# A change to a kernel

A Trainium2 kernel in raw Bass. Each change is traced through the code before it is run; then its result is given, and at the end why.

## The inputs

From the reference program:

~~~python
D_MODEL = 1024
BATCH = 1
SEQ = 256
DEPTH = 1
CHUNK = 64
N_HEADS = 8
HEAD_DIM = 64
ATTN_WIDTH = N_HEADS * HEAD_DIM
N_IDX_HEADS = 4
IDX_DIM = 64
TOPK_MAX = 256
Q_BLOCK = 128
POOL_WINDOWS = (2, 4, 8, 16)
N_POOL_GROUPS = 4
POOL_WIDTH = 512
POOL_GROUP = POOL_WIDTH // N_POOL_GROUPS
N_BRANCHES = 2
PEER_HEADS = 8
PEER_QDIM = 128
PEER_HALF = PEER_QDIM // 2
N_KEYS = 128
N_EXPERTS = N_KEYS * N_KEYS
PEER_TOPK = 16
TOKEN_BLOCK = 128
EPS = 1e-6
IN_SIZES = (ATTN_WIDTH, HEAD_DIM, HEAD_DIM, N_IDX_HEADS * IDX_DIM, IDX_DIM, N_IDX_HEADS, POOL_WIDTH, N_BRANCHES * D_MODEL)
IN_WIDTH = sum(IN_SIZES)
DEPTH_2 = 2
N_MIXERS = 2
N_A = (DEPTH_2 + 1) // N_MIXERS
N_B = DEPTH_2 // N_MIXERS
S5_WIDTH = D_MODEL
S5_GROUP = 16
S5_GROUPS = S5_WIDTH // S5_GROUP
S5_STATE = 64
S5_CHUNK = 128
S5_DT_MIN = 1e-3
S5_DT_MAX = 1e-1
HEAD_DIM_2 = D_MODEL // N_HEADS
ATTN_WIDTH_2 = N_HEADS * HEAD_DIM_2
MOBA_BLOCK = 256
MOBA_TOPK = 3
ROPE_THETA = 500000.0
ROT_DIM = HEAD_DIM_2 // 4
def setup_inputs(seed=0):
    out = dict(first_inputs(seed))
    for name, value in second_inputs(seed + 1).items():
        if name != "x":
            out[name + "_2"] = value
    return out
def setup_inputs(seed=0):
    import zlib
    import numpy as np
    out = dict(_drawn_inputs(seed))
    spreads = {}
    factors = {'g_norm1': 2.914,
     'g_q': 8.0,
     'g_k': 8.0,
     'g_ik': 4.483,
     'ffn_norm_2': 3.695,
     'mix_norm_2': 6.15,
     's5_a_re_2': 8.0,
     's5_b_re_2': 3.077,
     's5_b_im_2': 3.013,
     's5_c_re_2': 3.144,
     's5_c_im_2': 3.063,
     'moba_q_norm_2': 8.0,
     'moba_k_norm_2': 8.0}
    for name, (base, spread) in spreads.items():
        noise = np.random.default_rng([zlib.crc32(name.encode()), seed]).standard_normal(out[name].shape)
        drawn = base * np.exp(spread * noise) if base else spread * noise
        out[name] = __import__('jax').numpy.asarray(drawn.astype(out[name].dtype))
    for name, factor in factors.items():
        out[name] = (out[name] * factor).astype(out[name].dtype)
    return out
~~~

## The kernel

This version passes the check below. Parts that the changes do not touch are left out, as marked.

~~~python
from contextlib import ExitStack
import numpy as np
import concourse.bass as bass
from concourse import mybir
F32 = mybir.dt.float32
F32R = mybir.dt.float32r
U32 = mybir.dt.uint32
ALU = mybir.AluOpType
ACT = mybir.ActivationFunctionType
AX_X = mybir.AxisListType.X
P = 128
D = 1024
DC = D // P
T = 256
TT = T // P
# ... lines 16 to 18 left out
NH, HD = 8, 64
# ... lines 20 to 30 left out
FF = 2816
FU = FF // P
SG, SP_, SN = 64, 64, 16
NPAIR = SG // 2
HALF = T // 2
MH, MD = 8, 128
ROT = MD // 8
NS = 4
SLOT = 3072
ADW = 768
# ... lines 41 to 67 left out
PLAN = unit_plan()
UNIT = {(name, i): u for u, (name, i, _) in enumerate(PLAN)}
TWO_CHUNKS = ("tz", "zg", "up", "pq", "s5in", "glu")
HALVES = {}
for _name, _i, _ in PLAN:
    if _name in TWO_CHUNKS:
        HALVES[(_name, _i)] = len(HALVES)
SPLIT = {}
for _name, _i, _ in PLAN:
    if _name in ("s5in", "qkv"):
        SPLIT[(_name, _i)] = len(SPLIT)
# ... lines 79 to 91 left out
def build(nc, a, out):
    ctx = ExitStack()
    with ctx:
        def sb(name, shape, dt=F32):
            return ctx.enter_context(nc.sbuf_tensor(name, shape, dt))
        def sem(name):
            return ctx.enter_context(nc.semaphore(name))
        ring = sb("ring", [P, NS, SLOT])
        X = sb("X", [P, TT, D])
        XN = sb("XN", [P, TT, D])
        hT_at = nc.sbuf_base
        hT = sb("hT", [P, DC, T])
        ident = sb("ident", [P, P])
        zeros = sb("zeros", [P, P])
        ones = sb("ones", [P, P])
# ... lines 107 to 109 left out
        ada = sb("ada", [P, 6, DC])
        A1 = sb("A1", [P, DC])
        stat = sb("stat", [P, 16])
# ... lines 113 to 118 stand in the diff
        base = [base_lo[:, 0, :, :], base_lo[:, 1, :, :], base_hi[:, 0, :, :], base_hi[:, 1, :, :]]
# ... lines 120 to 123 left out
        h_hi = split_at("h_hi", [P, DC, T], hT_at)
        h_lo = split_at("h_lo", [P, DC, T], arena_at + 4 * 14336)
        gu_hi = split_at("gu_hi", [P, 2, 2 * D], arena_at + 4 * 16384)
        gu_lo = split_at("gu_lo", [P, 2, 2 * D], arena_at + 4 * 20480)
# ... lines 128 to 131 left out
        def part(at, *shape):
            n = int(np.prod(shape))
            v = arena[:, at:at + n]
            if len(shape) == 2:
                v = v.rearrange("p (a b) -> p a b", b=shape[1])
            if len(shape) == 3:
                v = v.rearrange("p (a b c) -> p a b c", b=shape[1], c=shape[2])
            return v
        brow = part(0, 4, D)
# ... lines 141 to 158 left out
        mixT = part(24904, DC, T)
# ... lines 160 to 166 left out
        def acc(r):
            if r >= 6:
                return XN[:, r - 6, 0:ADW]
            return acc4[:, (0, 1, 2, 0, 1, 3)[r], :]
# ... lines 171 to 177 left out
        BROW = [(2, 512, 768)] + [(r, lo, lo + 384) for r in range(3, 8) for lo in (0, 384)]
# ... lines 179 to 201 left out
        qkv = part(0, TT, 24, MD)
        msq = part(6144, 2, 16, MD)
        mrt = part(10240, 4, TT * 16, ROT)
        mqT = part(12288, MH, T)
# ... lines 206 to 212 stand in the diff
# ... lines 213 to 236 left out
        PB = [ctx.enter_context(nc.psum_tensor(f"PB{b}", [P, 512], F32)) for b in range(8)]
        x_here = sem("x_here")
# ... lines 239 to 242 left out
        ada_used, g2_full, a2_ready = sem("ada_used"), sem("g2_full"), sem("a2_ready")
        sk_here = sem("sk_here")
        c_here = sem("c_here")
        w_here = [sem(f"w_here{s}") for s in range(NS)]
        unit_done = sem("unit_done")
        half_done = sem("half_done")
        ident_ready = sem("ident_ready")
        dve_link, act_link, pool_link = sem("dve_link"), sem("act_link"), sem("pool_link")
# ... lines 251 to 257 stand in the diff
# ... lines 258 to 262 left out
        pt_full, pt_act, pt_dve = sem("pt_full"), sem("pt_act"), sem("pt_dve")
# ... lines 264 to 267 left out
        x_done = sem("x_done")
# ... lines 269 to 273 left out
        gu_done, silu_done, a_done = sem("gu_done"), sem("silu_done"), sem("a_done")
        pw_hi_done, pw_lo_done = sem("pw_hi_done"), sem("pw_lo_done")
# ... lines 276 to 282 stand in the diff
# ... lines 283 to 287 left out
        stored = sem("stored")
        def col(name):
            return cols[:, COLS[name][0]:COLS[name][1]]
        def w_chunk(u, c, k, kn=DC):
            o = (c * kn + k) * P
            return ring[:, u % NS, o:o + P]
        ffn_base = [UNIT[(f"ffn{f}", 0)] for f in range(4)]
# ... lines 295 to 300 stand in the diff
# ... lines 301 to 361 left out
# ... lines 362 to 399 stand in the diff
                    here(u)
                    for c in range(2):
                        banks_free(2 * i + c)
                        for k in range(DC):
                            mm = pe.matmul(PB[c][:, 0:T], lhsT=w_chunk(u, c, k), rhs=src[:, k, :],
# ... lines 405 to 412 stand in the diff
                        banks_free(2 * i + c)
                        for k in range(DC):
                            o = (c * DC + k) * P
                            for m, (w, h) in enumerate(products):
# ... lines 417 to 426 stand in the diff
                            for n in range(2):
# ... lines 428 to 433 stand in the diff
# ... lines 434 to 483 left out
            for t in range(TT):
                S = (t + 1) * P
# ... lines 486 to 489 left out
# ... lines 490 to 501 stand in the diff
                                       lhsT=col("g2")[:, 4 * m + j:4 * m + j + 1].broadcast_to([P, P]),
                                       rhs=ident[:, :], start=True, stop=True)
                    mm.then_inc(g2_full, 1)
            def logits(t):
                S = (t + 1) * P
# ... lines 507 to 529 left out
            for t in range(TT):
                Lt = (L, L1)[t]
                pe.wait_ge(p_ready, t + 1)
                for s in range(t + 1):
                    if t + s > 0:
# ... lines 535 to 541 stand in the diff
                                              ident[:, :])
                        mm.then_inc(pt_full, 1)
# ... lines 544 to 553 left out
            for i in range(4):
                u = UNIT[("up", i)]
                here(u)
                for c in range(2):
                    dc = 2 * i + c
                    if dc >= 2:
                        pe.wait_ge(mixT_done, dc - 1)
                    for b, src in enumerate((yat, ypT)):
                        for k in range(4):
                            mm = pe.matmul(PB[c][:, b * T:(b + 1) * T], lhsT=w_chunk(u, c, 4 * b + k),
# ... lines 564 to 570 stand in the diff
# ... lines 571 to 578 left out
            for i in range(4):
                u = UNIT[("pq", i)]
                here(u)
                for c in range(2):
# ... lines 583 to 588 left out
                    mm.then_inc(half_done if c == 0 else unit_done, 1)
# ... lines 590 to 592 left out
# ... lines 593 to 600 stand in the diff
# ... lines 601 to 604 left out
            def ffn(f):
                n, u0, a0 = N_FFN[f], ffn_base[f], FU * f
                def gate_up(j, i=0):
                    pe.wait_ge(gu_lo_done, i * NS + (a0 + j + 1))
                    pe.wait_ge(a_done, i * NS + (a0 + j + 1))
                    for b in range(2):
                        for k in range(DC):
                            o = (b * DC + k) * P
                            for m, (w, h) in enumerate(products):
                                mm = pe.matmul(PB[j % 2][:, b * T:(b + 1) * T], lhsT=w[:, j % 2, o:o + P],
                                               rhs=h[:, k, :], start=(k == 0 and m == 0),
                                               stop=(k == DC - 1 and m == 2))
                    mm.then_inc(gu_done, 1)
                def down(j, i=0, stop=False):
                    pe.wait_ge(a_done, i * NS + (a0 + j + 3))
                    pe.wait_ge(dn_lo_done, i * NS + (a0 + j + 1))
                    for t in range(TT):
                        for h in range(2):
                            for m, (x, w) in enumerate(((a_hi, dn_hi), (a_hi, dn_lo), (a_lo, dn_hi))):
# ... lines 624 to 637 stand in the diff
                        down(j, i)
                for j in range(LOOPS * NS, FU):
                    if j + 1 < FU:
# ... lines 641 to 649 stand in the diff
# ... lines 650 to 687 left out
# ... lines 688 to 710 stand in the diff
# ... lines 711 to 720 left out
            for t in range(TT):
                S = (t + 1) * P
# ... lines 723 to 752 left out
        def _(dve):
            v = nc.vector
            count = Count()
            def tell(ins, s):
                ins.then_inc(s, 1)
                dve.wait_ge(s, count.up(s))
            def note(ins, s):
                ins.then_inc(s, 1)
                count.up(s)
            def link(ins):
                tell(ins, dve_link)
            def newton(r, root, var, tmp_, s):
                link(v.reciprocal(r, root))
                link(v.tensor_tensor(tmp_, r, r, ALU.mult))
# ... lines 767 to 811 stand in the diff
                v.tensor_tensor(gu_lo[:, p % 2, :], ring[:, UNIT[(name, i)] % NS, 0:2 * D],
                                gu_hi[:, p % 2, :].bitcast(F32), ALU.subtract).then_inc(pw_lo_done, 1)
# ... lines 814 to 934 left out
            for t in range(TT):
                S = (t + 1) * P
# ... lines 937 to 943 left out
                for r in range(TOPK // 8):
                    link(v.max(top8[:, :], sc0))
# ... lines 946 to 952 stand in the diff
                    tell(v.scalar_tensor_tensor(out=row, in0=row, scalar=1.0, in1=PB[6 + m][:, :], op0=ALU.add,
                                                op1=ALU.mult), a2_ready)
# ... lines 955 to 966 left out
            for t in range(TT):
                S = (t + 1) * P
# ... lines 969 to 984 left out
            for dc in range(DC):
                i, c = dc // 2, dc % 2
                if c == 0:
                    dve.wait_ge(half_done, HALVES[("up", i)] + 1)
                else:
                    dve.wait_ge(unit_done, UNIT[("up", i)] + 1)
# ... lines 991 to 996 stand in the diff
                        xs = X[:, t, n * 512:(n + 1) * 512]
# ... lines 998 to 1021 stand in the diff
                wk = work[:, 0:src.shape[1]]
# ... lines 1023 to 1075 left out
                                    ALU.mult, ALU.mult).then_inc(diag_done, 1)
# ... lines 1077 to 1082 stand in the diff
            dve.wait_ge(diag_done, TT * NSLOT)
# ... lines 1084 to 1087 left out
            def ffn(f):
                n, u0, a0 = N_FFN[f], ffn_base[f], FU * f
                def split_gate_up(j, i=0):
                    dve.wait_ge(gu_hi_done, i * NS + (a0 + j + 1))
                    v.tensor_tensor(gu_lo[:, j % 2, :], ring[:, (u0 + j) % NS, 0:2 * D], gu_hi[:, j % 2, :].bitcast(F32),
                                    ALU.subtract).then_inc(gu_lo_done, 1)
# ... lines 1094 to 1097 left out
                def activation(j, i=0):
                    dve.wait_ge(silu_done, i * NS + (a0 + j + 1))
                    dve.wait_ge(a_done, i * NS + (a0 + j + 2))
                    v.tensor_tensor(act_a[:, :], PB[j % 2][:, T:2 * T], act_gs[:, j % 2, :],
                                    ALU.mult).then_inc(prod_done, 1)
                    dve.wait_ge(prod_done, i * NS + (a0 + j + 1))
                    dve.wait_ge(unit_done, i * NS + (u0 + j - 1))
                    v.tensor_copy(a_hi[:, j % 2, :], act_a[:, :]).then_inc(a_hi_done, 1)
# ... lines 1106 to 1112 stand in the diff
                    with dve.Fori(0, rolled) as i:
# ... lines 1114 to 1117 left out
                for j in range(rolled * NS, FU):
                    if j + 1 < FU:
                        split_gate_up(j + 1)
                    activation(j)
# ... lines 1122 to 1131 stand in the diff
                if 1 <= j < 13:
# ... lines 1133 to 1164 left out
                elif 18 <= j < 20:
                    b = j - 18
                    pr, cs = slice(64 * b, 64 * b + 64), slice(SN * b, SN * (b + 1))
                    link(v.tensor_copy(CC[pr, 0, :, cs], cp_re[pr]))
# ... lines 1169 to 1177 stand in the diff
                half, q = i // 8, i % 8
# ... lines 1179 to 1217 left out
                                                in1=PB[6 + k % 2][:, 0:HALF], op0=ALU.mult, op1=ALU.add), y_done)
# ... lines 1219 to 1231 stand in the diff
                dve.wait_ge(unit_done, UNIT[("qkv", 2 * m + 1)] + 1)
# ... lines 1233 to 1270 left out
            for t in range(TT):
                S = (t + 1) * P
# ... lines 1273 to 1280 left out
                for s in range(t + 1):
                    dve.wait_ge(pt_full, 6 + 2 * (t + s) + 2)
                    tell(v.tensor_copy(mPT[:, s, 1, :], PB[7][:, :]), pt_dve)
                dve.wait_ge(av_full, 3 + t)
# ... lines 1285 to 1292 stand in the diff
            s = nc.scalar
            count = Count()
            def tell(ins, sm):
                ins.then_inc(sm, 1)
                act.wait_ge(sm, count.up(sm))
            act.dma_start(cols[:, :], a["cols"]).then_inc(cols_here, 16)
            act.dma_start(X[:, :, :], a["x"].rearrange("(t p) d -> p t d", p=P)).then_inc(x_here, 16)
# ... lines 1300 to 1336 stand in the diff
            tell(s.activation(s5p[:, 0, :], col("log_dt"), ACT.Exp), ang_ready)
# ... lines 1338 to 1368 left out
            def relus(t):
                S = (t + 1) * P
# ... lines 1371 to 1381 left out
# ... lines 1382 to 1388 stand in the diff
            def exps(base, t, Lt, S, scale):
# ... lines 1390 to 1405 left out
            for g in range(4):
                act.wait_ge(pg_full, g + 1)
                tell(s.activation(ypT[:, g, :], PB[g % 2][:, 0:T], ACT.Copy, scale=col("s_pool")[:, g:g + 1]), pg_done)
# ... lines 1409 to 1415 stand in the diff
# ... lines 1416 to 1436 left out
            def ffn(f):
                n, u0, a0 = N_FFN[f], ffn_base[f], FU * f
                def lead_gate_up(j, i=0):
                    u = u0 + j
                    act.wait_ge(w_here[u % NS], i * 16 + 16 * (u // NS + 1))
                    act.wait_ge(a_done, i * NS + (a0 + j + 1))
                    s.copy(gu_hi[:, j % 2, :], ring[:, u % NS, 0:2 * D]).then_inc(gu_hi_done, 1)
                def lead_down(j, i=0):
                    act.wait_ge(unit_done, i * NS + (u0 + j - 1))
                    s.copy(dn_hi[:, j % 2, :], ring[:, (u0 + j) % NS, 2 * D:3 * D]).then_inc(dn_hi_done, 1)
                def silu(j, i=0):
                    act.wait_ge(gu_done, i * NS + (a0 + j + 1))
                    act.wait_ge(a_done, i * NS + (a0 + j + 1))
# ... lines 1450 to 1457 stand in the diff
# ... lines 1458 to 1461 left out
                for j in range(LOOPS * NS, FU):
                    if j + 1 < FU:
                        lead_gate_up(j + 1)
# ... lines 1465 to 1498 stand in the diff
                act.wait_ge(mqT_full, i + 1)
                dst = (mqT if i < 4 else mkT)[:, 2 * (i % 4):2 * (i % 4) + 2, :]
                tell(s.copy(dst, PB[6][:, :].rearrange("p (h q) -> p h q", h=2)), mqT_act)
# ... lines 1502 to 1507 stand in the diff
            g = nc.gpsimd
            count = Count()
            def tell(ins, sm):
                ins.then_inc(sm, 1)
                pool.wait_ge(sm, count.up(sm))
            def link(ins):
                tell(ins, pool_link)
# ... lines 1515 to 1613 left out
    qkv = f["moba_w_qkv_2"][0]
# ... lines 1615 to 1652 left out
~~~

## The check

Each version is built for the chip and then run in the instruction-level simulator with its race detector on. The run must end, and the outputs must be finite and agree with the reference within bounds. A version can fail by a data race, a semaphore race, a deadlock, NaN or inf, wrong values, a read of memory that it has not written, or a refusal by the build. The simulator fills memory that was never written with NaN and refuses most reads of bytes that still belong to an earlier tile.

## Change 1, to the kernel above

~~~diff
--- before.py
+++ after.py
@@ -113,6 +113,7 @@
         hstat = sb("hstat", [P, 4, 32])
         act_gs = sb("act_gs", [P, 2, T])
         act_a = sb("act_a", [P, T])
+        dg = act_a.rearrange("p (t k) -> p t k", k=P)
         s5p = sb("s5p", [P, 16, NPAIR])
         base_lo = sb("base_lo", [P, 2, NPAIR, 16])
         base_hi = sb("base_hi", [P, 2, NPAIR, 8])
@@ -206,7 +207,7 @@
         mkT = part(14336, MH, T)
         mL = part(16384, MH, T)
         mPT = part(18432, 2, 2, 4 * P)
-        moT = part(20480, MH, T)
+        moT = part(6144, MH, T)
         causal = part(24576, P)
         hflat = arena[:, 14336:16384]
         def hpart(at, a_, b_):
@@ -251,7 +252,8 @@
         ada_full, ada_ready = sem("ada_full"), sem("ada_ready")
         brow_full, brow_done = sem("brow_full"), sem("brow_done")
         var_ready, root_ready, rstd_ready = sem("var_ready"), sem("root_ready"), sem("rstd_ready")
-        xn_act, xn_dve, h2_ready = sem("xn_act"), sem("xn_dve"), sem("h2_ready")
+        sq_act, dg_ready, h2_ready = sem("sq_act"), sem("dg_ready"), sem("h2_ready")
+        t0_full, wo_scaled = sem("t0_full"), sem("wo_scaled")
         tr_full, hT_dve, hT_act = sem("tr_full"), sem("hT_dve"), sem("hT_act")
         natq_out, nat_out = sem("natq_out"), sem("nat_out")
         hvar_ready, hroot_ready, qk_ready = sem("hvar_ready"), sem("hroot_ready"), sem("qk_ready")
@@ -276,7 +278,7 @@
         gu_hi_done, gu_lo_done, dn_hi_done, dn_lo_done = (sem("gu_hi_done"), sem("gu_lo_done"), sem("dn_hi_done"),
                                                           sem("dn_lo_done"))
         prod_done, a_hi_done = sem("prod_done"), sem("a_hi_done")
-        hs_dve = sem("hs_dve")
+        hs_act, hs_dve = sem("hs_act"), sem("hs_dve")
         ang_ready, trig_ready, s5p_ready = sem("ang_ready"), sem("trig_ready"), sem("s5p_ready")
         tab_ready, tab_built = sem("tab_ready"), sem("tab_built")
         u_done, bu_full, v_parts = sem("u_done"), sem("bu_full"), sem("v_parts")
@@ -295,6 +297,9 @@
         LOOPS = FU // NS
         N_FFN, N_S5, N_MOBA = (2, 4, 5, 7), 3, 6
         SPLIT_NORM = 2
+        T0_ORDER = ("wo", "ffn0", "s5out", "ffn1", "ffn2", "mo", "ffn3")
+        def tr_bank(n, q):
+            return PB[(6, 7, 2 if n in (0, 1, N_S5) else 1, 6)[q]]
         block = ctx.enter_context(nc.Block())
         @block.sync
         def _(sp):
@@ -362,38 +367,34 @@
             load("qkv", 12)
             load("mo", 4)
             load_ffn(3)
-            sp.wait_ge(x_done, 4 * 8)
-            sp.dma_start(out.rearrange("(t p) d -> p t d", p=P), X[:, :, :]).then_inc(stored, 16)
-            sp.wait_ge(stored, 16)
+            for t in range(TT):
+                sp.wait_ge(x_done, 4 * 7 + 2 * t + 2)
+                sp.dma_start(out[t * P:(t + 1) * P, :], X[:, t, :]).then_inc(stored, 16)
+            sp.wait_ge(stored, 32)
         @block.tensor
         def _(pe):
             def here(u):
                 pe.wait_ge(w_here[u % NS], 16 * (u // NS + 1))
             def h_ready(n):
-                if n < SPLIT_NORM:
-                    pe.wait_ge(hT_dve, 4 * (n + 1))
-                else:
-                    pe.wait_ge(hs_dve, 12 * (n - SPLIT_NORM + 1))
+                pe.wait_ge(hT_dve, 4 * (n + 1))
                 pe.wait_ge(hT_act, 4 * (n + 1))
-            def transposes(n):
-                if n == 1:
-                    pe.wait_ge(h2_ready, TT)
-                else:
-                    pe.wait_ge(xn_act, n + 1)
-                    pe.wait_ge(xn_dve, n + 1)
+            def h_pair_ready(n, q):
+                pe.wait_ge(hs_dve, 8 * (n - SPLIT_NORM) + 2 * q + 2)
+            def transposes(n, then=lambda q: None):
+                pe.wait_ge(dg_ready, n + 1)
                 for q in range(4):
-                    if q >= 2 and n >= SPLIT_NORM:
-                        pe.wait_ge(hs_dve, 12 * (n - SPLIT_NORM) + (4, 6)[q - 2])
-                    elif q == 2:
+                    if q == 3 and n >= SPLIT_NORM:
+                        pe.wait_ge(hs_dve, 8 * (n - SPLIT_NORM) + 2)
+                    elif q == 3:
                         pe.wait_ge(hT_dve, 4 * n + 2)
-                    elif q == 3:
-                        pe.wait_ge(hT_act, 4 * n + 2)
                     for j in range(2):
                         for t in range(TT):
                             dc = 2 * q + j
-                            mm = pe.transpose(PB[6 + q % 2][:, j * T + t * P:j * T + (t + 1) * P],
-                                              XN[:, t, dc * P:(dc + 1) * P], ident[:, :])
+                            mm = pe.matmul(tr_bank(n, q)[:, j * T + t * P:j * T + (t + 1) * P],
+                                           lhsT=X[:, t, dc * P:(dc + 1) * P], rhs=dg[:, t, :], start=True, stop=True)
                     mm.then_inc(tr_full, 1)
+                for q in range(4):
+                    then(q)
             def chunks(name, n, src, banks_free):
                 for i in range(n):
                     u = UNIT[(name, i)]
@@ -405,8 +406,21 @@
                                            start=(k == 0), stop=(k == DC - 1))
                         mm.then_inc(half_done if c == 0 else unit_done, 1)
             products = ((gu_hi, h_hi), (gu_hi, h_lo), (gu_lo, h_hi))
+            def split_first(name, n, q):
+                h_pair_ready(n, q)
+                w_part = SPLIT[(name, 0)]
+                pe.wait_ge(pw_lo_done, w_part + 1)
+                for c in range(2):
+                    for k in (2 * q, 2 * q + 1):
+                        o = (c * DC + k) * P
+                        for m, (w, h) in enumerate(products):
+                            mm = pe.matmul(PB[c][:, 0:T], lhsT=w[:, w_part % 2, o:o + P], rhs=h[:, k, :],
+                                           start=(k == 0 and m == 0), stop=(k == DC - 1 and m == 2),
+                                           skip_group_check=True)
+                    if q == 3:
+                        mm.then_inc(half_done if c == 0 else unit_done, 1)
             def split_chunks(name, n, banks_free):
-                for i in range(n):
+                for i in range(1, n):
                     w_part = SPLIT[(name, i)]
                     pe.wait_ge(pw_lo_done, w_part + 1)
                     for c in range(2):
@@ -417,10 +431,13 @@
                                 mm = pe.matmul(PB[c][:, 0:T], lhsT=w[:, w_part % 2, o:o + P], rhs=h[:, k, :],
                                                start=(k == 0 and m == 0), stop=(k == DC - 1 and m == 2))
                         mm.then_inc(half_done if c == 0 else unit_done, 1)
-            def natural(name, src):
+            def natural(name, src, ready=None):
                 for i in range(4):
                     u = UNIT[(name, i)]
-                    here(u)
+                    if ready is None:
+                        here(u)
+                    else:
+                        pe.wait_ge(ready, i + 1)
                     for kk in range(2):
                         k = 2 * i + kk
                         for t in range(TT):
@@ -428,6 +445,8 @@
                                 mm = pe.matmul(PB[2 + 2 * t + n][:, :], lhsT=src[:, k, t * P:(t + 1) * P],
                                                rhs=ring[:, u % NS, kk * D + n * 512:kk * D + (n + 1) * 512],
                                                start=(k == 0), stop=(k == DC - 1))
+                            if k == DC - 1 and t == 0:
+                                mm.then_inc(t0_full, 1)
                     mm.then_inc(unit_done, 1)
             def free01(done, before):
                 def wait(c):
@@ -490,12 +509,16 @@
                 mm.then_inc(idx_full, 1)
             def ada_rows():
                 pe.wait_ge(ada_used, ADA_HALVES)
-                for n, (r, lo, hi) in enumerate(BROW):
+                for j in range(2 * DC):
+                    r, o = divmod(3 * D + j * P, ADW)
+                    mm = pe.matmul(PB[6][:, j:j + 1], lhsT=acc(r)[:, o:o + P], rhs=ones[:, 0:1], start=True, stop=True)
+                mm.then_inc(brow_full, 1)
+                for n, (r, lo, hi) in enumerate(BROW, 1):
                     if n >= 2:
                         pe.wait_ge(brow_done, n - 1)
                     pe.matmul(PB[6 + n % 2][:, 0:hi - lo], lhsT=ones[:, :], rhs=acc(r)[:, lo:hi],
                               start=True, stop=True).then_inc(brow_full, 1)
-                pe.wait_ge(brow_done, len(BROW))
+                pe.wait_ge(brow_done, len(BROW) + 1)
                 for m in range(2):
                     for j in range(4):
                         mm = pe.matmul(PB[6 + m][:, j * P:(j + 1) * P],
@@ -535,7 +558,7 @@
                         pe.wait_ge(pt_act, t + s)
                         pe.wait_ge(pt_dve, t + s)
                     else:
-                        pe.wait_ge(a2_ready, 2)
+                        pe.wait_ge(a2_ready, 3)
                     for r in range(2):
                         for j in range(4):
                             mm = pe.transpose(PB[6 + r][:, j * P:(j + 1) * P], Lt[:, 2 * j + r, s * P:(s + 1) * P],
@@ -564,7 +587,7 @@
                                            rhs=src[:, k, :], start=(k == 0), stop=(k == 3))
                     mm.then_inc(half_done if c == 0 else unit_done, 1)
             pe.wait_ge(mixT_done, DC)
-            natural("wo", mixT)
+            natural("wo", mixT, wo_scaled)
             transposes(1)
             h_ready(1)
             def key_scores(h):
@@ -593,8 +616,9 @@
             pe.wait_ge(x_done, 4)
             for t in range(TT):
                 for n in range(2):
-                    mm = pe.matmul(PB[2 + 2 * t + n][:, :], lhsT=zeros[:, :], rhs=XN[:, t, 0:512], start=True,
-                                   stop=False, skip_group_check=True)
+                    mm = pe.matmul(PB[2 + 2 * t + n][:, :], lhsT=zeros[:, :],
+                                   rhs=zeros[:, :].unsqueeze(1).broadcast_to([P, 4, P]), start=True, stop=False,
+                                   skip_group_check=True)
                 for n in range(t * NSLOT, (t + 1) * NSLOT):
                     pe.wait_ge(diag_done, n + 1)
                     for h in range(2):
@@ -624,14 +648,27 @@
                                 mm = pe.matmul(PB[2 + 2 * t + h][:, :], lhsT=x[:, j % 2, t * P:(t + 1) * P],
                                                rhs=w[:, j % 2, h * 512:(h + 1) * 512],
                                                start=False, stop=(stop and m == 2), skip_group_check=True)
+                        if stop and t == 0:
+                            mm.then_inc(t0_full, 1)
                     mm.then_inc(unit_done, 1)
-                transposes(n)
-                h_ready(n)
-                gate_up(0)
-                for t in range(TT):
-                    for h in range(2):
-                        pe.matmul(PB[2 + 2 * t + h][:, :], lhsT=zeros[:, :], rhs=X[:, t, 0:512],
-                                  start=True, stop=False, skip_group_check=True)
+                def gate_up_first(q):
+                    h_pair_ready(n, q)
+                    pe.wait_ge(gu_lo_done, a0 + 1)
+                    for b in range(2):
+                        for k in (2 * q, 2 * q + 1):
+                            o = (b * DC + k) * P
+                            for m, (w, h) in enumerate(products):
+                                mm = pe.matmul(PB[0][:, b * T:(b + 1) * T], lhsT=w[:, 0, o:o + P],
+                                               rhs=h[:, k, :], start=False, stop=(k == DC - 1 and m == 2),
+                                               skip_group_check=True)
+                    if q == 3:
+                        mm.then_inc(gu_done, 1)
+                pe.wait_ge(a_done, a0 + 2)
+                pe.wait_ge(x_done, 4 * n)
+                for b in (0, 2, 3, 4, 5):
+                    pe.matmul(PB[b][:, :], lhsT=zeros[:, :], rhs=zeros[:, :].unsqueeze(1).broadcast_to([P, 4, P]),
+                              start=True, stop=False, skip_group_check=True)
+                transposes(n, gate_up_first)
                 with pe.Fori(0, LOOPS) as i:
                     for j in range(NS):
                         gate_up(j + 1, i)
@@ -641,9 +678,8 @@
                         gate_up(j + 1)
                     down(j, stop=(j == FU - 1))
             ffn(0)
-            transposes(N_S5)
-            h_ready(N_S5)
             pe.wait_ge(a_done, FU + 2)
+            transposes(N_S5, lambda q: split_first("s5in", N_S5, q))
             split_chunks("s5in", 4, lambda c: pe.wait_ge(u_done, c - 1) if c >= 2 else None)
             pe.wait_ge(u_done, 8)
             pe.wait_ge(x_done, 12)
@@ -688,23 +724,27 @@
             natural("s5out", yT)
             ffn(1)
             ffn(2)
-            transposes(N_MOBA)
-            h_ready(N_MOBA)
-            for m in range(6):
+            def qkv_pair(m, q):
+                w_part = SPLIT[("qkv", 2 * m + q // 2)]
+                pe.wait_ge(pw_lo_done, w_part + 1)
+                for k in (2 * q, 2 * q + 1):
+                    for t in range(TT):
+                        for p_, (w, h) in enumerate(products):
+                            mm = pe.matmul(PB[2 + 2 * (m % 2) + t][:, :], lhsT=h[:, k, t * P:(t + 1) * P],
+                                           rhs=w[:, w_part % 2, (k % 4) * 512:(k % 4 + 1) * 512],
+                                           start=(k == 0 and p_ == 0), stop=(k == DC - 1 and p_ == 2))
+                if q % 2:
+                    mm.then_inc(unit_done, 1)
+            def qkv_first(q):
+                h_pair_ready(N_MOBA, q)
+                qkv_pair(0, q)
+            transposes(N_MOBA, qkv_first)
+            for m in range(1, 6):
                 if m >= 2:
                     pe.wait_ge(mq_act, m - 1)
                     pe.wait_ge(mq_dve, m - 1)
-                for i in range(2):
-                    w_part = SPLIT[("qkv", 2 * m + i)]
-                    pe.wait_ge(pw_lo_done, w_part + 1)
-                    for kk in range(4):
-                        k = 4 * i + kk
-                        for t in range(TT):
-                            for p_, (w, h) in enumerate(products):
-                                mm = pe.matmul(PB[2 + 2 * (m % 2) + t][:, :], lhsT=h[:, k, t * P:(t + 1) * P],
-                                               rhs=w[:, w_part % 2, kk * 512:(kk + 1) * 512],
-                                               start=(k == 0 and p_ == 0), stop=(k == DC - 1 and p_ == 2))
-                    mm.then_inc(unit_done, 1)
+                for q in range(4):
+                    qkv_pair(m, q)
             pe.wait_ge(qk_ready, 2)
             for i in range(8):
                 if i >= 2:
@@ -767,45 +807,35 @@
                 link(v.scalar_tensor_tensor(out=tmp_, in0=tmp_, scalar=-0.5, in1=var, op0=ALU.mult, op1=ALU.mult))
                 tell(v.scalar_tensor_tensor(out=r, in0=tmp_, scalar=1.5, in1=r, op0=ALU.add, op1=ALU.mult), s)
             def norm(n, meanwhile=lambda: None):
-                for t in range(TT):
-                    ins = v.tensor_tensor_reduce(out=XN[:, t, :], in0=X[:, t, :], in1=X[:, t, :], scale=1.0, scalar=0.0,
-                                                 op0=ALU.mult, op1=ALU.add, accum_out=stat[:, t:t + 1])
-                link(ins)
+                link(v.tensor_tensor_reduce(out=XN[:, 1, :], in0=X[:, 1, :], in1=X[:, 1, :], scale=1.0, scalar=0.0,
+                                            op0=ALU.mult, op1=ALU.add, accum_out=stat[:, 1:2]))
+                dve.wait_ge(sq_act, n + 1)
                 tell(v.tensor_scalar(stat[:, 2:4], stat[:, 0:2], 1.0 / D, EPS, ALU.mult, ALU.add), var_ready)
                 meanwhile()
                 dve.wait_ge(root_ready, n + 1)
                 newton(stat[:, 6:8], stat[:, 4:6], stat[:, 2:4], stat[:, 8:10], rstd_ready)
-                tell(v.tensor_scalar(XN[:, 1, :], X[:, 1, :], stat[:, 7:8], None, ALU.mult), xn_dve)
+                link(v.tensor_scalar(dg[:, 0, :], ident[:, :], stat[:, 6:7], None, ALU.mult))
+                tell(v.tensor_scalar(dg[:, 1, :], ident[:, :], stat[:, 7:8], None, ALU.mult), dg_ready)
             def evac_h(n, scale, shift):
                 for q in (0, 2):
                     dve.wait_ge(tr_full, 4 * n + q + 1)
                     for j in range(2):
                         dc = 2 * q + j
-                        src = PB[6][:, j * T:(j + 1) * T]
-                        if scale is None:
-                            ins = v.tensor_copy(hT[:, dc, :], src)
-                        elif shift is None:
-                            ins = v.tensor_scalar(hT[:, dc, :], src, scale[:, dc:dc + 1], None, ALU.mult)
-                        else:
-                            ins = v.tensor_scalar(hT[:, dc, :], src, scale[:, dc:dc + 1], shift[:, dc:dc + 1],
-                                                  ALU.mult, ALU.add)
-                        tell(ins, hT_dve)
+                        tell(v.tensor_scalar(hT[:, dc, :], tr_bank(n, q)[:, j * T:(j + 1) * T], scale[:, dc:dc + 1],
+                                             shift[:, dc:dc + 1], ALU.mult, ALU.add), hT_dve)
             def gain(n):
                 return col("gain")[:, (n - 2) * DC:(n - 1) * DC]
             def split_h(n):
-                for q in range(4):
-                    if q % 2:
-                        dve.wait_ge(hT_act, 4 * n + 2 * (q // 2) + 2)
-                    else:
-                        dve.wait_ge(tr_full, 4 * n + q + 1)
-                        for dc in (2 * q, 2 * q + 1):
-                            note(v.tensor_scalar(h_hi[:, dc, :], PB[6][:, (dc % 2) * T:(dc % 2 + 1) * T],
-                                                 gain(n)[:, dc:dc + 1], None, ALU.mult), hs_dve)
-                        dve.wait_ge(hs_dve, count.n[hs_dve.name])
-                    for dc in (2 * q, 2 * q + 1):
-                        note(v.scalar_tensor_tensor(out=h_lo[:, dc, :], in0=PB[6 + q % 2][:, (dc % 2) * T:(dc % 2 + 1) * T],
-                                                    scalar=gain(n)[:, dc:dc + 1], in1=h_hi[:, dc, :].bitcast(F32),
-                                                    op0=ALU.mult, op1=ALU.subtract), hs_dve)
+                for dc in range(DC):
+                    dve.wait_ge(hs_act, DC * (n - SPLIT_NORM) + dc + 1)
+                    note(v.scalar_tensor_tensor(out=h_lo[:, dc, :],
+                                                in0=tr_bank(n, dc // 2)[:, (dc % 2) * T:(dc % 2 + 1) * T],
+                                                scalar=gain(n)[:, dc:dc + 1], in1=h_hi[:, dc, :].bitcast(F32),
+                                                op0=ALU.mult, op1=ALU.subtract), hs_dve)
+            def split_next_block(f):
+                dve.wait_ge(gu_hi_done, FU * f + 1)
+                v.tensor_tensor(gu_lo[:, 0, :], ring[:, ffn_base[f] % NS, 0:2 * D], gu_hi[:, 0, :].bitcast(F32),
+                                ALU.subtract).then_inc(gu_lo_done, 1)
             def trail(name, i):
                 p = SPLIT[(name, i)]
                 dve.wait_ge(pw_hi_done, p + 1)
@@ -946,7 +976,9 @@
                     link(v.match_replace(out=sc0, in_to_replace=top8[:, :], in_values=sc0, imm_value=GONE))
                 tell(v.tensor_scalar(maskb[:, t, 0:S], sc0, -2e38, NEG, ALU.is_gt, ALU.mult), mask_ready)
             def a2_row():
-                dve.wait_ge(brow_done, len(BROW))
+                dve.wait_ge(brow_done, len(BROW) + 1)
+                tell(v.scalar_tensor_tensor(out=ada[:, 4, :], in0=ada[:, 4, :], scalar=1.0, in1=col("g2"), op0=ALU.add,
+                                            op1=ALU.mult), a2_ready)
                 for m in range(2):
                     dve.wait_ge(g2_full, m + 1)
                     row = brow[:, 2, m * 512:(m + 1) * 512]
@@ -991,6 +1023,11 @@
                 link(v.tensor_tensor(tmp[:, 0, 0:T], PB[c][:, 0:T], sg[:, dc, :], ALU.mult))
                 link(v.tensor_tensor(tmp[:, 1, 0:T], PB[c][:, T:2 * T], sg[:, DC + dc, :], ALU.mult))
                 tell(v.tensor_tensor(mixT[:, dc, :], tmp[:, 0, 0:T], tmp[:, 1, 0:T], ALU.add), mixT_done)
+                for i in ((), (0,), (1,), (2, 3))[dc // 2] if dc % 2 else ():
+                    u = UNIT[("wo", i)]
+                    dve.wait_ge(w_here[u % NS], 16 * (u // NS + 1))
+                    wv = ring[:, u % NS, 0:2 * D].rearrange("p (a b) -> p a b", b=D)
+                    tell(v.tensor_tensor(wv, wv, brow[:, 0, :].unsqueeze(1).broadcast_to([P, 2, D]), ALU.mult), wo_scaled)
             def residual(row):
                 for t in range(TT):
                     for n in range(2):
@@ -998,24 +1035,26 @@
                         link(v.tensor_tensor(tmp[:, n, :], PB[2 + 2 * t + n][:, :], brow[:, row, n * 512:(n + 1) * 512],
                                              ALU.mult))
                         tell(v.tensor_tensor(xs, xs, tmp[:, n, :], ALU.add), x_done)
-            def residual_plain(scale):
+            def residual_plain(scale, name, last):
                 for t in range(TT):
+                    if t == 0:
+                        dve.wait_ge(t0_full, T0_ORDER.index(name) + 1)
+                    else:
+                        dve.wait_ge(unit_done, last + 1)
                     for n in range(2):
                         xs = X[:, t, n * 512:(n + 1) * 512]
-                        ins = v.scalar_tensor_tensor(out=xs, in0=PB[2 + 2 * t + n][:, :], scalar=scale, in1=xs,
-                                                     op0=ALU.mult, op1=ALU.add)
-                        if t == TT - 1 and n == 1:
-                            tell(ins, x_done)
-                        else:
-                            note(ins, x_done)
-            dve.wait_ge(unit_done, UNIT[("wo", 3)] + 1)
-            residual(0)
+                        note(v.scalar_tensor_tensor(out=xs, in0=PB[2 + 2 * t + n][:, :], scalar=scale, in1=xs,
+                                                    op0=ALU.mult, op1=ALU.add), x_done)
+                dve.wait_ge(x_done, count.n[x_done.name])
+            residual_plain(1.0, "wo", UNIT[("wo", 3)])
             norm(1)
-            dve.wait_ge(xn_act, 2)
-            for t in range(TT):
-                link(v.tensor_tensor(XN[:, t, :], XN[:, t, :], brow[:, 2, :], ALU.mult))
-                tell(v.tensor_tensor(XN[:, t, :], XN[:, t, :], brow[:, 1, :], ALU.add), h2_ready)
-            evac_h(1, None, None)
+            evac_h(1, ada[:, 4, :], ada[:, 3, :])
+            def h2_rows():
+                dve.wait_ge(tr_full, 8)
+                for t in range(TT):
+                    link(v.scalar_tensor_tensor(out=XN[:, t, :], in0=X[:, t, :], scalar=stat[:, 6 + t:7 + t],
+                                                in1=brow[:, 2, :], op0=ALU.mult, op1=ALU.mult))
+                    tell(v.tensor_tensor(XN[:, t, :], XN[:, t, :], brow[:, 1, :], ALU.add), h2_ready)
             def top16(vals, idx, src):
                 link(v.max(vals[:, 0:8], src))
                 link(v.max_index(idx[:, 0:8], vals[:, 0:8], src))
@@ -1077,6 +1116,8 @@
             for k in range(LEAD):
                 for step in range(4):
                     route(k, step)
+                if k == 0:
+                    h2_rows()
             for g in range(NGRP):
                 k, step = divmod(g, PK // GRP)
                 gathered(g, lambda: route(k + LEAD, step) if k + LEAD < NUNIT else None)
@@ -1106,7 +1147,10 @@
                     dve.wait_ge(a_hi_done, i * NS + (a0 + j + 1))
                     v.tensor_tensor(a_lo[:, j % 2, :], act_a[:, :], a_hi[:, j % 2, :].bitcast(F32),
                                     ALU.subtract).then_inc(a_done, 1)
-                norm(n, lambda: split_gate_up(0))
+                if f:
+                    norm(n)
+                else:
+                    norm(n, lambda: split_gate_up(0))
                 split_h(n)
                 rolled = LOOPS if f else 0
                 if rolled:
@@ -1122,10 +1166,17 @@
                     split_down(j)
                     if f == 0:
                         s5_tables(j)
-                dve.wait_ge(unit_done, u0 + FU)
                 dve.wait_ge(a_done, a0 + FU + 2)
                 count.n[a_done.name] = a0 + FU + 2
-                residual_plain(0.5)
+                if f == 0:
+                    trail("s5in", 0)
+                    trail("s5in", 1)
+                elif f == 1:
+                    split_next_block(2)
+                elif f == 2:
+                    trail("qkv", 0)
+                    trail("qkv", 1)
+                residual_plain(0.5, f"ffn{f}", u0 + FU - 1)
             def grid(x):
                 return x.rearrange("p n (h l) -> p n h l", l=16)
             def s5_tables(j):
@@ -1169,9 +1220,9 @@
                     link(v.tensor_scalar(CC[pr, 1, :, cs], cp_re[pr], -1.0, None, ALU.mult))
                     tell(v.tensor_scalar(CC[pr, 2, :, cs], cp_im[pr], -1.0, None, ALU.mult), tab_ready)
             ffn(0)
-            norm(N_S5, lambda: trail("s5in", 0))
+            norm(N_S5)
             split_h(N_S5)
-            for i in range(1, 4):
+            for i in range(2, 4):
                 trail("s5in", i)
             dve.wait_ge(tab_ready, 2)
             for i in range(16):
@@ -1219,13 +1270,12 @@
             for c in range(DC):
                 dve.wait_ge(sig_done, c + 1)
                 tell(v.tensor_tensor(yT[:, c, :], yT[:, c, :], gT[:, c, :], ALU.mult), g2_done)
-            dve.wait_ge(unit_done, UNIT[("s5out", 3)] + 1)
-            residual_plain(1.0)
+            split_next_block(1)
+            residual_plain(1.0, "s5out", UNIT[("s5out", 3)])
             ffn(1)
             ffn(2)
-            norm(N_MOBA, lambda: trail("qkv", 0))
+            norm(N_MOBA)
             split_h(N_MOBA)
-            trail("qkv", 1)
             for m in range(6):
                 if m < 5:
                     trail("qkv", 2 * m + 2)
@@ -1285,8 +1335,8 @@
                 link(v.tensor_copy(moT[:, 0:4, t * P:(t + 1) * P], PB[0][:, :].rearrange("p (j q) -> p j q", j=4)))
                 tell(v.tensor_copy(moT[:, 4:8, t * P:(t + 1) * P], PB[1][:, :].rearrange("p (j q) -> p j q", j=4)),
                      av_done)
-            dve.wait_ge(unit_done, UNIT[("mo", 3)] + 1)
-            residual_plain(1.0)
+            split_next_block(3)
+            residual_plain(1.0, "mo", UNIT[("mo", 3)])
             ffn(3)
         @block.scalar
         def _(act):
@@ -1300,37 +1350,38 @@
             act.dma_start(rows[:, :], a["rows"].partition_broadcast(P)).then_inc(small_here, 16)
             act.dma_start(rope[:, :, :, :], a["rope"]).then_inc(small_here, 16)
             act.dma_start(wgrp[:, :, :], a["w_grp"]).then_inc(small_here, 16)
-            def lead(name, i, after):
+            def lead(name, i, free, count_free):
                 u, p = UNIT[(name, i)], SPLIT[(name, i)]
                 act.wait_ge(w_here[u % NS], 16 * (u // NS + 1))
-                act.wait_ge(unit_done, after)
+                act.wait_ge(free, count_free)
                 s.copy(gu_hi[:, p % 2, :], ring[:, u % NS, 0:2 * D]).then_inc(pw_hi_done, 1)
             def split_h(n):
-                for q in (1, 3):
+                for q in range(4):
                     act.wait_ge(tr_full, 4 * n + q + 1)
                     for j in range(2):
                         dc = 2 * q + j
-                        tell(s.activation(h_hi[:, dc, :], PB[7][:, j * T:(j + 1) * T], ACT.Copy,
-                                          scale=gain(n)[:, dc:dc + 1]), hT_act)
+                        tell(s.activation(h_hi[:, dc, :], tr_bank(n, q)[:, j * T:(j + 1) * T], ACT.Copy,
+                                          scale=gain(n)[:, dc:dc + 1]), hs_act)
             def norm(n):
+                if n:
+                    act.wait_ge(x_done, 4 * n - 2)
+                else:
+                    act.wait_ge(x_here, 16)
+                tell(s.activation(XN[:, 0, :], X[:, 0, :], ACT.Square, accum_out=stat[:, 0:1]), sq_act)
                 act.wait_ge(var_ready, n + 1)
                 tell(s.activation(stat[:, 4:6], stat[:, 2:4], ACT.Sqrt), root_ready)
-                act.wait_ge(rstd_ready, n + 1)
-                tell(s.activation(XN[:, 0, :], X[:, 0, :], ACT.Copy, scale=stat[:, 6:7]), xn_act)
             def evac_h(n, scale, shift):
                 for q in (1, 3):
                     act.wait_ge(tr_full, 4 * n + q + 1)
                     for j in range(2):
                         dc = 2 * q + j
-                        src = PB[7][:, j * T:(j + 1) * T]
-                        if scale is None:
-                            ins = s.copy(hT[:, dc, :], src)
-                        elif shift is None:
-                            ins = s.activation(hT[:, dc, :], src, ACT.Copy, scale=scale[:, dc:dc + 1])
-                        else:
-                            ins = s.activation(hT[:, dc, :], src, ACT.Identity, bias=shift[:, dc:dc + 1],
-                                               scale=scale[:, dc:dc + 1])
-                        tell(ins, hT_act)
+                        tell(s.activation(hT[:, dc, :], tr_bank(n, q)[:, j * T:(j + 1) * T], ACT.Identity,
+                                          bias=shift[:, dc:dc + 1], scale=scale[:, dc:dc + 1]), hT_act)
+            def lead_next_block(f):
+                u0 = ffn_base[f]
+                act.wait_ge(w_here[u0 % NS], 16 * (u0 // NS + 1))
+                act.wait_ge(a_done, FU * f + 1)
+                s.copy(gu_hi[:, 0, :], ring[:, u0 % NS, 0:2 * D]).then_inc(gu_hi_done, 1)
             def gain(n):
                 return col("gain")[:, (n - 2) * DC:(n - 1) * DC]
             act.wait_ge(cols_here, 16)
@@ -1382,7 +1433,9 @@
             relus(1)
             flat = brow.rearrange("p a b -> p (a b)")
             at = 0
-            for n, (_, lo, hi) in enumerate(BROW):
+            act.wait_ge(brow_full, 1)
+            tell(s.copy(ada[:, 3:5, :].rearrange("p a b -> p (a b)"), PB[6][:, 0:2 * DC]), brow_done)
+            for n, (_, lo, hi) in enumerate(BROW, 1):
                 act.wait_ge(brow_full, n + 1)
                 tell(s.copy(flat[:, at:at + hi - lo], PB[6 + n % 2][:, 0:hi - lo]), brow_done)
                 at += hi - lo
@@ -1409,7 +1462,8 @@
             for t in range(TT):
                 p_copies(t, PT, 0)
             norm(1)
-            evac_h(1, None, None)
+            act.wait_ge(a2_ready, 1)
+            evac_h(1, ada[:, 4, :], ada[:, 3, :])
             def keep_scores(h):
                 act.wait_ge(sc_full, h + 1)
                 tell(s.copy(sco[:, :, 2 * h:2 * h + 2, :], PB[6 + h % 2][:, :].rearrange("p (t b k) -> p t b k", t=2, b=2)),
@@ -1450,8 +1504,7 @@
                     s.activation(act_gs[:, j % 2, :], PB[j % 2][:, 0:T], ACT.Silu).then_inc(silu_done, 1)
                 if f == 0:
                     act.wait_ge(uv_used, TT * NSLOT)
-                act.wait_ge(unit_done, u0)
-                lead_gate_up(0)
+                    lead_next_block(0)
                 norm(n)
                 split_h(n)
                 with act.Fori(0, LOOPS) as i:
@@ -1465,34 +1518,36 @@
                     silu(j)
                     lead_down(j)
             ffn(0)
-            lead("s5in", 0, UNIT[("s5in", 0)])
+            lead("s5in", 0, a_done, FU + 1)
+            lead("s5in", 1, a_done, FU + 2)
             norm(N_S5)
             split_h(N_S5)
-            lead("s5in", 1, UNIT[("s5in", 0)])
             for c in range(DC):
                 wait_chunk("s5in", c // 2, c % 2)
                 tell(s.copy(uT[:, c, :], PB[c % 2][:, 0:T]), u_done)
                 if c % 2 and c // 2 + 2 < 4:
-                    lead("s5in", c // 2 + 2, UNIT[("s5in", c // 2)] + 1)
+                    lead("s5in", c // 2 + 2, unit_done, UNIT[("s5in", c // 2)] + 1)
             act.wait_ge(y_done, 16)
             tell(s.activation(gT, yT, ACT.Gelu_apprx_tanh), g_ready)
             for c in range(DC):
                 wait_chunk("glu", c // 2, c % 2)
                 tell(s.activation(yT[:, c, :], PB[c % 2][:, 0:T], ACT.Sigmoid), sig_done)
+            lead_next_block(1)
             ffn(1)
+            lead_next_block(2)
             ffn(2)
-            lead("qkv", 0, UNIT[("qkv", 0)])
+            lead("qkv", 0, a_done, 3 * FU + 1)
+            lead("qkv", 1, a_done, 3 * FU + 2)
             norm(N_MOBA)
             split_h(N_MOBA)
-            lead("qkv", 1, UNIT[("qkv", 0)])
             for m in range(6):
                 if m < 5:
-                    lead("qkv", 2 * m + 2, UNIT[("qkv", 2 * m)] + 1)
+                    lead("qkv", 2 * m + 2, unit_done, UNIT[("qkv", 2 * m)] + 1)
                 act.wait_ge(unit_done, UNIT[("qkv", 2 * m + 1)] + 1)
                 tell(s.copy(qkv[:, 0, 4 * m:4 * m + 4, :], PB[2 + 2 * (m % 2)][:, :].rearrange("p (h d) -> p h d", h=4)),
                      mq_act)
                 if m < 5:
-                    lead("qkv", 2 * m + 3, UNIT[("qkv", 2 * m + 1)] + 1)
+                    lead("qkv", 2 * m + 3, unit_done, UNIT[("qkv", 2 * m + 1)] + 1)
             act.wait_ge(hvar_ready, 2)
             tell(s.activation(hstat[:, 1, :], hstat[:, 0, :], ACT.Sqrt), hroot_ready)
             for i in (0, 2, 4, 6):
@@ -1502,6 +1557,8 @@
             for t in range(TT):
                 exps(2, t, mL, (t + 1) * P, MD ** -0.5)
                 p_copies(t, mPT, 6)
+            act.wait_ge(pt_full, 12)
+            lead_next_block(3)
             ffn(3)
         @block.gpsimd
         def _(pool):
~~~

### Trace

1. Hunks in order.
- `dg`: view of `act_a` as [P, 2, 128]. `moT` moves from 20480 to 6144, over `msq`.
- Semaphores: `xn_*` go; `sq_act`, `dg_ready`, `t0_full`, `wo_scaled`, `hs_act` come. `tr_bank(n, q)` gives banks 6, 7, 2 or 1, 6.
- SP: two stores, at `x_done` 30 and 32.
- PE: `transposes` becomes matmuls of `X` against `dg`; `split_first`, `gate_up_first`, `qkv_first` run inside it; `natural` increments `t0_full`; `ada_rows` adds 16 column matmuls into `PB[6]`; the zero matmuls move before the transposes and cover banks 0, 2, 3, 4, 5.
- DVE: `norm` writes `dg`; `split_h` writes `h_lo` only; `wo` weights are scaled in `ring`; `residual_plain` waits per tile; `h2_rows`, `split_next_block` and earlier `trail` calls are added.
- ACT: `norm` squares tile 0; `split_h` covers all four q; `lead` and `lead_next_block` move earlier.

2. Does a matmul carry two increments? In `natural`, at k = 7, `t0_full` goes on the last matmul of t = 0; `mm` is then rebound, so `unit_done` lands on t = 1. `down` does the same. Each carries one. `T0_ORDER` matches PE order: wo, ffn0, s5out, ffn1, ffn2, mo, ffn3, values 1 to 7.

3. Does `residual_plain` read a bank under write? At t = 0 DVE reads `PB[2]`, `PB[3]` while PE finishes `PB[4]`, `PB[5]`: different banks. At t = 1 `dve.wait_ge(unit_done, last + 1)` holds it.

4. `x_done` counts. Four per residual: wo 4, peer 8, ffn0 12, s5out 16, ffn1 20, ffn2 24, mo 28, ffn3 32, agreeing with the old `4 * 8` and with `pe.wait_ge(x_done, 12)`. ACT `norm(n)` waits `4 * n - 2`: n = 1 gives 2, n = 2 gives 6, n = 7 gives 26, each tile 0 of the previous residual. The store at 30 reads `X[:, 0]` while DVE writes `X[:, 1]`, disjoint.

5. ACT's Square writes `XN[:, 0, :]` and `stat[:, 0:1]`. For n = 1, `acc(6)` in `XN` was last read by PE in `ada_rows`, and ACT has waited on every `brow_full`. For n = 2 ACT passes `uv_used` at `TT * NSLOT` first; the reader of the h2 rows is left out. The previous reader of `stat[:, 0:2]` precedes `var_ready`, which ACT awaited. DVE reads it after `dve.wait_ge(sq_act, n + 1)`.

6. `dg` against `act_a`. DVE writes `dg` after `dve.wait_ge(a_done, a0 + FU + 2)` of the earlier block. The next `act_a` write in `activation(0)` waits `silu_done`, behind `gu_done`, which sits on a matmul after the transposes; the Trainium skill, "TensorE: Matmul & The Clock Gate", states that matmuls start and end in program order. Both halves of `dg` are written before `dg_ready`. The product is X[token, d] times rstd[token], fp32 operands from SBUF.

7. Transpose banks. For n of 2 and above, `tr_full` at 4n+q+1 releases ACT, `hs_act` releases DVE per dc, and q = 3 reuses `PB[6]` after `hs_dve` at 8(n−2)+2, which covers dc 0 and 1 on both engines. In ffn, bank 1 serves q = 2: `pe.wait_ge(a_done, a0 + 2)` covers the old gate-up reads, and `gate_up(1)` overwrites it only after `h_pair_ready(n, 3)`. For N_S5, bank 2 follows the ffn0 residual through `dg_ready`. For N_MOBA, `qkv_first` writes banks 2 and 3 while banks 7, 1, 6 are read, no overlap.

8. Do ACT and DVE meet inside one bank? Each q puts dc = 2q in columns 0:256 and dc = 2q+1 in columns 256:512 of the same `tr_bank(n, q)`, all 128 partitions. Run n = 2, q = 0:
- ACT: activation on `PB[6][:, 0:256]`, `tell` increments `hs_act` to 1 and waits for it; then activation on `PB[6][:, 256:512]`.
- DVE: `dve.wait_ge(hs_act, DC * (n - SPLIT_NORM) + dc + 1)` passes at 1 for dc = 0, and `scalar_tensor_tensor` reads `PB[6][:, 0:256]`.
The same increment releases both reads, and no line orders ACT's dc = 1 read against DVE's dc = 0 read. The pattern repeats for dc 2/3 in `PB[7]`, dc 4/5 in `PB[1]`, dc 6/7 in `PB[6]`. The removed code waited `hT_act` at `4 * n + 2 * (q // 2) + 2`, both ACT reads, before DVE touched `PB[7]`; that wait went with the block. The Trainium skill, "PSUM — Partial Sum Buffer", states that two engines on one bank and quadrant at once collide, a ScalarE read against a VectorE read included, even on disjoint columns. This is an unordered bank conflict on the printed lines.

9. Accumulation flags. In ffn, `PB[0]` is zeroed with `start=True` over 512 columns; `gate_up_first` adds with `start=False` to both halves, and the transposes start only banks 6, 7, 1. `split_first` starts `PB[0]` and `PB[1]` once each at k = 0; N_S5 keeps its transposes on banks 6, 7 and 2. The zero `rhs` repeats 128 elements with step 0 in a free dim, 512 columns, one bank; the Trainium skill does not say whether a zero step is accepted on the moving operand.

10. Early `lead` calls. `lead("s5in", 0, a_done, FU + 1)`: by the waits in `down`, `a_done` is 2 plus the finished activations, so 23 means j = 20 is done, the last user of `gu` slot 0; 24 covers j = 21, slot 1. `SPLIT` gives s5in 0..3 and qkv 4..15, so the parities fit. `lead_next_block(1)` overwrites slot 0 after ACT's `wait_chunk` on every s5in chunk; `lead_next_block(3)` follows `pt_full` 12, after the qkv matmuls. Do the early loads deadlock on `ring`? Unit u needs unit u−4 finished: s5in 1 needs ffn unit 19, which does not depend on these calls. The load waits themselves are left out.

11. `moT` at 6144..8192. The old place lay under `gu_lo` (20480 onward), which `split_next_block(3)` now writes while PE reads `moT`; the move avoids that. `msq` was last used before `qk_ready`. `gu_hi` slot 0 spans 16384..18432, equal to `mL`, whose transposes end at `pt_full` 12.

12. `ada_rows`. Offsets 3072 + 128j give r = 4, 5, 6 with o ≤ 640, inside `ADW`. `brow_full` and `brow_done` shift by one everywhere; n = 2 reuses `PB[6]` after `brow_done` 1. `a2_ready` reaches 3, matching the PE wait; ACT reads `ada[:, 4, :]` after value 1, and `ada[:, 3, :]` is its own `tell`ed write.

13. `wo` scaling and `h2_rows`. With `wo` 0..3 following `up` 0..3 in the four slots, `wo` i is scaled after `up` i+1 is done, so its load can land. `natural` waits `wo_scaled` i+1. `h2_rows` writes `XN` after `sq_act` and reads `stat[:, 6:8]` before norm 2 rewrites it on DVE.

14. Weighing. The counts, flags and aliases close on printed lines. The one open fault is step 8, first met in `split_h(2)` of ffn0, where ACT and DVE read `PB[6]` with nothing between them; it recurs in all six split norms. The forecast is a PSUM bank conflict reported as a data race.

Verdict before the run: it fails with a data race (chance of passing: 30 in 100).

### Result

The version failed with a data race.

~~~text
PsumBankConflict: PSUM bank conflict (core 0): Activation READ(PB6) and the earlier DVE READ(PB6) both use PSUM bank 6, partitions 0-31, and nothing orders them: the earlier instruction is DVE instruction #1595 and engine Activation is only synchronized with DVE instructions through #1594.
Prior Instruction I-7503 : DVE TensorScalarPtr wait:S[hs_act]>=1 out=[dt.float32r@h_lo_50_set:[[2048, 128], [1, 256]]] in=[dt.float32@PB6_set:[[512, 128], [1, 256]], dt.float32@cols_set+72:[[228, 128], [1, 1]], dt.float32@h_hi_49_set:[[2048, 128], [1, 256]]] op0=AluOpType.mult reverse0=False op1=AluOpType.subtract reverse1=False apply_transpose=False is_tensor_scalar_addr=False is_scalar_tensor_tensor=True is_tensor_tensor_scan=False negate_second_output=False  update:S[hs_dve]++1
Current Instruction I-9467 : ACT Activation wait:S[hs_act]>=1 out=[dt.float32r@h_hi_49_set+256:[[2048, 128], [1, 256]]] in=[dt.float32@PB6_set+256:[[512, 128], [1, 256]], 0, dt.float32@cols_set+73:[[228, 128], [1, 1]], 0] func=ActivationFunctionType.Copy  update:S[hs_act]++1
~~~

## Trying a fix

Step 8 found it. In the message, DVE I-7503 (`hs_act` >= 1, dc 0) and Activation I-9467 (PB6+256, dc 1) share bank 6. DVE must wait for both ACT reads of each pair; the single wait in `split_h` serves every split norm.

~~~diff
--- before.py
+++ after.py
@@ -828,5 +828,5 @@
             def split_h(n):
                 for dc in range(DC):
-                    dve.wait_ge(hs_act, DC * (n - SPLIT_NORM) + dc + 1)
+                    dve.wait_ge(hs_act, DC * (n - SPLIT_NORM) + 2 * (dc // 2) + 2)
                     note(v.scalar_tensor_tensor(out=h_lo[:, dc, :],
                                                 in0=tr_bank(n, dc // 2)[:, (dc % 2) * T:(dc % 2 + 1) * T],
~~~

The targets become 2, 2, 4, 4, 6, 6, 8, 8 per norm, so both ACT reads precede either DVE read of a bank. ACT reaches q = 3 through PE, whose `hs_dve` wait of 2 needs only `hs_act` 2, so no cycle forms. Increments stay one per dc. The remaining risk is a later fault that this stop hid, above all where early leads write over arena parts whose readers are left out. Chance of passing: 77 in 100.

The patched version passed the check.

The run confirms that order between the two engines' reads of each bank is enough for this check; the patched version was not run on a chip. The patch cures the fault. It gives up the overlap of DVE's even-dc read with ACT's odd-dc read, which was the fault itself, and keeps the rest of the change. `evac_h` needs no like edit: there only ACT reads `PB[7]` and only DVE reads `PB[2]`, and `PB[6]` passes from DVE to ACT behind PE's `hT_dve` wait and ACT's `tr_full` wait.

## Why change 1 failed

The deciding rule is in the Trainium skill, "PSUM — Partial Sum Buffer": two engines must not access one bank and 32-partition quadrant at once, read against read and disjoint columns included. Before the change, `split_h` kept this rule on `PB[7]` by its wait for `hT_act`, and ACT's `split_h` read no part of `PB[6]`.

On a chip, by that page, overlapping reads raise `PSUM_COLLISION` with status 1004 and mostly return wrong data; not run.

The trace in hindsight. The forecast was right, and step 8 decided it.

Step 13 is false in one case: "`wo` i is scaled after `up` i+1 is done". `wo` 0, 1, 2 follow `up` 1, 2, 3, but `wo` 3 follows `up` 3, at dc = 7.

Steps 5, 10 and 13 rested partly on left-out lines: the h2 reader, the load waits and the unit order. Step 11 did too, for the last use of `msq`, so step 14 is wrong to say that the counts, flags and aliases close on printed lines. The patched version keeps those lines and the zero-step `rhs` of step 9, so the build and simulator accept them.

To carry over. When two engines access the same PSUM bank and quadrant, check that each access of one is ordered before or after each access of the other, reads and disjoint columns included; a wait for only the columns that one engine depends on need not order the rest.
